# A change to a kernel

A Trainium2 kernel in Tile. Each change is traced through the code before it is run; then its result is given, and at the end why.

## The inputs

From the reference program:

~~~python
D_MODEL = 1024
BATCH = 1
SEQ = 1024
DEPTH = 2
D_INNER = 2 * D_MODEL
N_BRANCH = 4
BRANCH_W = D_INNER // N_BRANCH
HGRN_HEADS = 4
RET_HEADS = 4
RET_DECAY_EXP0 = 5.0
ROPE_BASE = 10000.0
SSM_HEAD_DIM = 64
SSM_HEADS = BRANCH_W // SSM_HEAD_DIM
SSM_GROUPS = 2
SSM_STATE = 128
SSM_CONV = 4
SSM_CONV_CH = BRANCH_W + 2 * SSM_GROUPS * SSM_STATE
SSM_DT_MIN = 0.001
SSM_DT_MAX = 0.1
GLA_HEADS = 4
GLA_KEY_W = BRANCH_W // 2
GLA_LOWRANK = 16
GLA_GATE_TEMP = 16.0
CHUNK = 64
EPS = 1e-6
IN_SPLITS = (
    BRANCH_W, BRANCH_W, BRANCH_W, BRANCH_W,
    BRANCH_W, BRANCH_W, BRANCH_W, BRANCH_W,
    BRANCH_W, SSM_CONV_CH, SSM_HEADS,
    GLA_KEY_W, GLA_KEY_W, BRANCH_W, BRANCH_W, GLA_LOWRANK,
)
IN_PROJ_W = 8 * BRANCH_W + BRANCH_W + SSM_CONV_CH + SSM_HEADS + 2 * GLA_KEY_W + 2 * BRANCH_W + GLA_LOWRANK
kernel_name = 'hybrid_parallel_heads_decoder'
_first_inputs = setup_inputs
_narrow_inputs = setup_inputs
~~~

The reference program's inputs, by name, type and shape:

~~~text
x: float32 [1, 1024, 1024]
c: float32 [1, 1024]
w_ada: float32 [2, 1024, 3072]
b_ada: float32 [2, 3072]
norm_g: float32 [2, 1024]
w_in: float32 [2, 1024, 7192]
hgrn_lb_logits: float32 [2, 512]
hgrn_onorm_g: float32 [2, 512]
ret_onorm_g: float32 [2, 512]
ssm_conv_w: float32 [2, 4, 1024]
ssm_conv_b: float32 [2, 1024]
ssm_dt_bias: float32 [2, 8]
ssm_a_log: float32 [2, 8]
ssm_d: float32 [2, 8]
ssm_norm_g: float32 [2, 512]
gla_w_gk2: float32 [2, 16, 256]
gla_b_gk2: float32 [2, 256]
gla_onorm_g: float32 [2, 512]
w_out: float32 [2, 2048, 1024]
final_g: float32 [1024]
~~~

## The kernel

This version passes the check below. Parts that the changes do not touch are left out, as marked.

~~~python
from collections import deque
from contextlib import ExitStack
import numpy as np
import concourse.bacc as bacc
import concourse.bass as bass
import concourse.tile as tile
from concourse import mybir
from concourse.bass_utils import run_bass_kernel_spmd
F32 = mybir.dt.float32
F32R = mybir.dt.float32r
I32 = mybir.dt.int32
U8 = mybir.dt.uint8
BF16 = mybir.dt.bfloat16
AF = mybir.ActivationFunctionType
ALU = mybir.AluOpType
MUL, ADD, SUB = ALU.mult, ALU.add, ALU.subtract
PSUM = bass.MemoryType.PSUM
P = 128
D = 1024
KT = D // P
L = 1024
NT = L // P
DEPTH = 2
EPS = 1e-6
C = 128
NC = L // C
RSQRT_SEED = 0x5F3759DF
LEVELS = (1, 2, 4, 8, 16)
AQ, AFG, AI, AG = 0, 512, 1024, 1536
RQ, RK, RV, RG = 2048, 2560, 3072, 3584
MZ, MX, MDT = 4096, 4608, 5632
GQ, GK, GV, GG, GLR = 5640, 5896, 6152, 6664, 7176
NDL = 24
F_UNITS, T_UNITS = {}, {}
F_COLS, T_COLS = [], []
def _f(name, col):
    F_UNITS[name] = len(F_COLS)
    F_COLS.append(col)
def _t(name, c0, c1):
    T_UNITS[name] = len(T_COLS)
    T_COLS.append((c0, c1))
# ... lines 42 to 59 left out
COLS, NCOLS = {}, 0
def _col(name, n):
    global NCOLS
    COLS[name] = (NCOLS, n)
    NCOLS += n
# ... lines 65 to 74 left out
ROWS, NROWS = {}, 0
def _row(name, n):
    global NROWS
    ROWS[name] = (NROWS, n)
    NROWS += n
# ... lines 80 to 85 left out
CST, NCST = {}, 0
def _cst(name, n):
    global NCST
    CST[name] = (NCST, n)
    NCST += n
# ... lines 91 to 99 left out
    def put(name, a):
        o, n = CST[name]
        out[:, o : o + n] = np.asarray(a).reshape(P, n)
# ... lines 103 to 117 left out
def level_masks():
    r = np.arange(P) % 32
    parts = [np.broadcast_to((r[:, None] == np.arange(32)[None, :])[:, None, :], (P, NC, 32))]
    for h in LEVELS:
        u = np.arange(16)
        t = (u // h) * 2 * h + h + u % h
        ok = (r[:, None] // (2 * h) == t[None, :] // (2 * h)) & (r[:, None] % (2 * h) < h)
        parts.append(np.broadcast_to(ok[:, None, :], (P, NC, 16)))
    return np.ascontiguousarray(np.concatenate([p.reshape(P, -1) for p in parts], axis=1).astype(np.float32))
def hybrid_trunk(ctx, nc, tc, t_in, out, gamma_c):
    vec, act, gp, pe = nc.vector, nc.scalar, nc.gpsimd, nc.tensor
    SL = 512
    cst = ctx.enter_context(tc.tile_pool(name="cst", bufs=1))
    wp = ctx.enter_context(tc.tile_pool(name="wp", bufs=4))
    big = ctx.enter_context(tc.tile_pool(name="big", bufs=11))
    mid = ctx.enter_context(tc.tile_pool(name="mid", bufs=5))
    yp = ctx.enter_context(tc.tile_pool(name="yp", bufs=4))
    sml = ctx.enter_context(tc.tile_pool(name="sml", bufs=4))
    pp = ctx.enter_context(tc.tile_pool(name="pp", bufs=4, space=PSUM))
    pm = ctx.enter_context(tc.tile_pool(name="pm", bufs=1, space=PSUM))
    seq = [0]
    def nm(s):
        seq[0] += 1
        return f"{s}_{seq[0]}"
    def big_t():
        return big.tile([P, 1024], F32, tag="b4", name=nm("b4"))
    def mid_t(n=512):
        return mid.tile([P, 512], F32, tag="b2", name=nm("b2"))[:, :n]
    def sm_t(tag, n, bufs=4, w=None):
        return sml.tile([P, w or n], F32, tag=tag, bufs=bufs, name=nm(tag))[:, :n]
    def ps_proj():
        return pp.tile([P, 512], F32, tag="pp", name=nm("pp"))
    def ps_mix(tag, bufs=1):
        return pm.tile([P, 512], F32, tag=tag, bufs=bufs, name=nm(tag))
    ready, spare, since = deque(), deque(), [0]
    def fill(ns):
        while ns > 0 and ready:
            try:
                d = next(ready[0])
            except StopIteration:
                ready.popleft()
                continue
            ns -= d
            since[0] += d
            if spare and since[0] >= 2500:
                since[0] = 0
                next(spare[0], None)
    def drain(*gens):
        while any(g in ready for g in gens):
            fill(1)
    def add(gen):
        ready.append(gen)
        return gen
    def run(mix):
        for ns in mix:
            fill(ns)
    cs = cst.tile([P, NCST], F32, name="cs")
    nc.scalar.dma_start(cs, t_in["cst"])
    cols = cst.tile([P, NCOLS], F32, name="cols")
    nc.sync.dma_start(cols, t_in["cols"])
    mk = cst.tile([P, 2 * (NC * 32 + 5 * NC * 16)], U8, name="mk")
    def k_(name, sub=None):
        o, n = CST[name]
        return cs[:, o : o + n]
    def col(name, j=None):
        o, n = COLS[name]
        return cols[:, o : o + n] if j is None else cols[:, o + j : o + j + 1]
    ident, upper, ones = k_("ident"), k_("upper"), k_("ones")
    after_r = cst.tile([P, P], F32R, name="after_r")
    vec.tensor_tensor(after_r, ones, upper, SUB)
    after = after_r.bitcast(F32)
    xs = cst.tile([P, NT, D], F32, name="xs")
    hh = [cst.tile([P, KT, 512], F32R, name=f"hh{i}") for i in range(2)]
    hl = [cst.tile([P, KT, 512], F32R, name=f"hl{i}") for i in range(2)]
    gate_b = cst.tile([P, D], F32, name="gate_b")
    ATs = [cst.tile([P, NC, C], F32, name=f"at{i}") for i in range(2)]
    Ds = cst.tile([P, 2 * NC * 32], F32, name="dg")
# ... lines 195 to 197 left out
    mhalf = cst.tile([P, 8], F32, name="mhalf")
    gp.memset(mhalf, -0.5)
    def rsqrt_of(ss, n, scale, eps):
        t = sm_t("rt", n, w=8)
        gp.tensor_scalar(t, ss, scale, eps, MUL, ADD)
        r = sm_t("ry", n, w=8)
        gp.tensor_tensor(r, t, mhalf[:, 0:n], ALU.pow)
        return r
    def bc(ap, shape):
        return ap.to_broadcast(shape)
    c_act = cst.tile([P, KT], F32, name="c_act")
    act.activation(c_act, col("c"), AF.Silu)
    gs = [cst.tile([P, KT], F32, name=f"gs{i}") for i in range(DEPTH)]
    sh = [cst.tile([P, KT], F32, name=f"sh{i}") for i in range(DEPTH)]
    def ada_sum(l, c0, n, out_):
        acc = big_t()[:, :n]
        out_.append(acc)
        for k in range(KT):
            for c in range(0, n, 512):
                w = wp.tile([P, 512], F32, tag="wa", bufs=1, name=nm("wa"))
                nc.sync.dma_start(w, t_in["w_ada"][l, k * P : (k + 1) * P, c0 + c : c0 + c + 512])
                ada_step(acc[:, c : c + 512], w, k)
                yield
    def ada_step(acc, w, k):
        if k == 0:
            vec.tensor_scalar(acc, w, c_act[:, 0:1], None, MUL)
        else:
            vec.scalar_tensor_tensor(acc, w, c_act[:, k : k + 1], acc, MUL, ADD)
    def columns_of(acc):
        n = acc.shape[1] // P
        ps = ps_mix("sc", 2)
        for j in range(n):
            pe.matmul(ps[:, j : j + 1], acc[:, j * P : (j + 1) * P], ones[:, 0:1], start=True, stop=True)
        return ps[:, 0:n]
    def set_shift(l, sums, k0=0):
        k = slice(k0, k0 + sums.shape[1])
        vec.tensor_tensor(sh[l][:, k], sums, col(("bsh", l))[:, k], ADD)
    def set_scale(l, sums, k0=0):
        k = slice(k0, k0 + sums.shape[1])
        vec.tensor_tensor(gs[l][:, k], sums, col(("bsc", l))[:, k], ADD)
        vec.scalar_tensor_tensor(gs[l][:, k], gs[l][:, k], 1.0, col(("ng", l))[:, k], ADD, MUL)
    def set_gate(l, acc):
        o, n = ROWS[("bg", l)]
        for i in range(2):
            s = slice(i * 512, i * 512 + 512)
            bgr = mid_t()
            nc.sync.dma_start(bgr, t_in["rows"][:, o + i * 512 : o + i * 512 + 512].partition_broadcast(P))
            ps = ps_mix("sc", 2)
            pe.matmul(ps, ones, acc[:, s], start=True, stop=True)
            vec.tensor_tensor(gate_b[:, s], ps, bgr, ADD)
    lb1 = cst.tile([P, 4], F32, name="lb1")
    om1 = cst.tile([P, 4], F32, name="om1")
# ... lines 250 to 262 left out
    def sum_squares(m, ss):
        junk = mid.tile([P, 1024], BF16, tag="b2", name=nm("junk"))
        act.activation(junk, xs[:, m, :], AF.Square, accum_out=ss)
    def squares(ms):
        ss = sm_t("ss", len(ms), w=8)
        for i, m in enumerate(ms):
            sum_squares(m, ss[:, i : i + 1])
        return ss
    def over_rms(ms, ss, engs=(gp,)):
        r = rsqrt_of(ss, len(ms), 1.0 / D, EPS)
        out_ = []
        for i, m in enumerate(ms):
            out_.append(big_t() if m < NT - 1 else gate_b)
            eng = engs[i % len(engs)]
            if eng is act:
                act.activation(out_[i], xs[:, m, :], AF.Copy, scale=r[:, i : i + 1])
            else:
                eng.tensor_scalar(out_[i], xs[:, m, :], r[:, i : i + 1], 0.0, MUL, ADD)
        return out_
    def columns(xr):
        xT = [big_t().rearrange("p (k t) -> p k t", k=2) for _ in range(KT // 2)]
        for j in range(4):
            for q in range(2):
                ps = ps_proj()
                for k in range(4):
                    pe.transpose(ps[:, k * P : (k + 1) * P], xr[j][:, (4 * q + k) * P : (4 * q + k + 1) * P], ident)
                for i in range(2):
                    act.copy(xT[2 * q + i][:, :, j * P : (j + 1) * P],
                             ps[:, 256 * i : 256 * i + 256].rearrange("p (k t) -> p k t", k=2))
        return [xT[k // 2][:, k % 2, :] for k in range(KT)]
    def modulated(l, half, xr=None, xT=None):
        for k in range(KT):
            if xT is not None:
                v = src = xT[k]
            else:
                v, src = mid_t(), ps_mix("sc", 2)
                for j in range(4):
                    pe.transpose(src[:, j * P : (j + 1) * P], xr[j][:, k * P : (k + 1) * P], ident)
            act.activation(v, src, AF.Identity, bias=sh[l][:, k : k + 1], scale=gs[l][:, k : k + 1])
            hi = hh[half][:, k, :]
            act.copy(hi, v)
            (gp if xT is not None and k%2 else vec).tensor_tensor(hl[half][:, k, :], v, hi.bitcast(F32), SUB)
            yield
    def split(raw, n, eng=vec):
        hi = wp.tile([P, SL], F32R, tag="hi", name=nm("whi"))[:, :n]
        lo = wp.tile([P, SL], F32R, tag="lo", name=nm("wlo"))[:, :n]
        act.copy(hi, raw)
        eng.tensor_tensor(lo, raw, hi.bitcast(F32), SUB)
        return hi, lo
    def raw_t(n):
        return wp.tile([P, SL], F32, tag="raw", bufs=2, name=nm("raw"))[:, :n]
    def load_f(l, name, s, eng=vec):
        raw = raw_t(512)
        nc.sync.dma_start(raw, t_in["wf"][l, F_UNITS[name]][:, s * 512 : (s + 1) * 512])
        return split(raw, 512, eng)
    def step_f(w, ps, half, k):
        hi, lo = w
        j = (k % 4) * P
        pe.matmul(ps, hi[:, j : j + P], hh[half][:, k, :], start=(k == 0), stop=False)
        pe.matmul(ps, lo[:, j : j + P], hh[half][:, k, :], start=False, stop=False)
        pe.matmul(ps, hi[:, j : j + P], hl[half][:, k, :], start=False, stop=(k == KT - 1))
    def proj_f(l, name, evac):
        pss = [ps_proj(), ps_proj()]
        for k in range(KT):
            if k % 4 == 0:
                w = load_f(l, name, k // 4)
            for half in range(2):
                step_f(w, pss[half], half, k)
                if k == KT - 1:
                    evac(half, pss[half])
                yield 640
    def first_f(l, names, evacs, order, mods, w, known=(KT, KT), first={}, made=0):
        pss = [[ps_proj(), ps_proj()] for _ in names]
        for n, (half, k) in enumerate(order):
            for f in first.get(n, ()):
                f()
            while made < min(n + 3, len(order)) and order[made][1] < known[order[made][0]]:
                next(mods[order[made][0]])
                made += 1
            for i, name in enumerate(names):
                if (i, k // 4) not in w:
                    w[(i, k // 4)] = load_f(l, name, k // 4)
                step_f(w[(i, k // 4)], pss[i][half], half, k)
                if k == KT - 1:
                    evacs[i](half, pss[i][half])
    def proj_t(l, name, evac):
        src = t_in["wt"][l, T_UNITS[name]]
        pss = [ps_proj() for _ in range(4)]
        for s in range(4):
            raw = raw_t(512)
            nc.sync.dma_start(raw, src[:, s * 512 : (s + 1) * 512])
            hi, lo = split(raw, 512)
            for k in (2 * s, 2 * s + 1):
                j = (k % 2) * 256
                for m in range(NT):
                    o = pss[m // 2][:, (m % 2) * 256 : (m % 2) * 256 + 256]
                    hhi = hh[m // 4][:, k, (m % 4) * P : (m % 4) * P + P]
                    hlo = hl[m // 4][:, k, (m % 4) * P : (m % 4) * P + P]
                    pe.matmul(o, hhi, hi[:, j : j + 256], start=(k == 0 and m % 2 == 0), stop=False,
                              skip_group_check=True)
                    pe.matmul(o, hhi, lo[:, j : j + 256], start=False, stop=False, skip_group_check=True)
                    pe.matmul(o, hlo, hi[:, j : j + 256], start=False, stop=(k == KT - 1), skip_group_check=True)
                    if k == KT - 1 and m % 2:
                        evac(m // 2, pss[m // 2].rearrange("p (m c) -> p m c", m=2))
                    yield 320
    def proj_t_wide(l, name, evac, extra):
        src = t_in["wt"][l, T_UNITS[name]].rearrange("p (k c) -> p k c", k=KT)
        sx = t_in["wdl"][l].rearrange("p (k c) -> p k c", k=KT)
        W = 256 + NDL
        sl = []
        for k0 in (0, 3, 6):
            n = min(3, KT - k0)
            raw = big_t()[:, : n * W]
            r3 = raw.rearrange("p (k c) -> p k c", k=n)
            nc.sync.dma_start(r3[:, :, 0:256], src[:, k0 : k0 + n, :])
            nc.sync.dma_start(r3[:, :, 256:W], sx[:, k0 : k0 + n, :])
            hi = big.tile([P, 1024], F32R, tag="b4", name=nm("whi"))[:, : n * W]
            lo = big.tile([P, 1024], F32R, tag="b4", name=nm("wlo"))[:, : n * W]
            act.copy(hi, raw)
            vec.tensor_tensor(lo, raw, hi.bitcast(F32), SUB)
            sl.append((hi, lo))
        yield 0
        for half in range(2):
            pss = [ps_proj() for _ in range(4)]
            for k in range(KT):
                hi, lo = sl[k // 3]
                j = (k % 3) * W
                for q in range(4):
                    o = pss[q][:, :W]
                    hhi = hh[half][:, k, q * P : (q + 1) * P]
                    hlo = hl[half][:, k, q * P : (q + 1) * P]
                    pe.matmul(o, hhi, hi[:, j : j + W], start=(k == 0), stop=False)
                    pe.matmul(o, hhi, lo[:, j : j + W], start=False, stop=False)
                    pe.matmul(o, hlo, hi[:, j : j + W], start=False, stop=(k == KT - 1))
                    if k == KT - 1:
                        evac(half * 4 + q, pss[q][:, 0:256])
                        extra(half * 4 + q, pss[q][:, 256:W])
                    yield 350
    yT = {}
    outs, live = deque(), [0]
    def to_feature_major(l, y, kt, half, apart=False):
# ... lines 404 to 408 left out
        ps = ps_mix("sc", 2)
        for c in range(4):
            pe.transpose(ps[:, c * P : (c + 1) * P], y[:, c, :], ident)
        if apart:
            b = big.tile([P, 1024], F32R, tag="b4", name=nm("y"))
            hi, lo = b[:, 0:512], b[:, 512:1024]
        else:
            hi = yp.tile([P, 512], F32R, tag="yh", name=nm("yh"))
            lo = yp.tile([P, 512], F32R, tag="yl", name=nm("yl"))
        g = col(("on", l), kt)
        act.activation(hi, ps, AF.Copy, scale=g)
        vec.scalar_tensor_tensor(lo, ps, g, hi.bitcast(F32), MUL, SUB)
        yT[(l, kt, half)] = (hi, lo)
    def head_norm_gate(po, gt, half, eps):
        ss = sm_t("ss", 4, w=8)
        for c in range(4):
            junk = sml.tile([P, 256], BF16, tag="junk", bufs=1, name=nm("junk"))[:, :P]
            act.activation(junk, po[:, c, :], AF.Square, accum_out=ss[:, c : c + 1])
        r = rsqrt_of(ss, 4, 1.0 / P, eps)
        y = mid_t().rearrange("p (c v) -> p c v", c=4)
        for c in range(4):
            vec.scalar_tensor_tensor(y[:, c, :], po[:, c, :], r[:, c : c + 1], gt[:, half * 4 + c, :], MUL, MUL)
        return y
    def vector_scores(Q, Kt, f, nh, tiles, Dg, decay):
        seg = Q[0].shape[2]
        def q_at(s0, n):
            return Q[s0 // seg][:, :, s0 % seg : s0 % seg + n]
        def split2(a, h):
            return a.rearrange("p e (b two h) -> p e b two h", two=2, h=h)
        ps = ps_mix("sc", 2)
        w = nh * 32
        for c in range(NC):
            for j in range(4):
                s0 = c * C + 32 * j
                pe.matmul(ps[32 * j : 32 * j + 32, c * w : c * w + w], Kt[:, s0 : s0 + 32], q_at(s0, 32),
                          start=True, stop=True)
        for i, q in enumerate(Q):
            vec.tensor_tensor(q, q, bc(f[:, i * seg : (i + 1) * seg].unsqueeze(1), [P, nh, seg]), MUL)
        vec.copy_predicated(Dg, mk[:, 0 : NC * w], ps[:, 0 : NC * w])
        T = f
        T2 = mid_t()
        rest = mid_t()
        off = 0
        yield 1300 + 700 * nh
        for li, h in enumerate((1, 2, 4, 8, 16, 32, 64)):
# ... lines 454 to 495 left out
            T = Tn
# ... lines 497 to 520 left out
    def keys_token_major(Kt, half, ke):
        ps = ps_mix("sc", 2)
        for i in range(4):
            c = half * 4 + i
            pe.transpose(ps[:, i * P : (i + 1) * P], Kt[:, c * C : (c + 1) * C], ident)
        act.copy(ke, ps.rearrange("p (c d) -> p c d", c=4))
    def scan(l, kt, AT, q_at, ke_at, v, gt, decay, eps, apart=False, between=None):
        S = None
        y = [None, None]
        for half in range(2):
# ... lines 531 to 541 left out
            for i, c in enumerate(cs_):
                if S is not None:
                    pe.matmul(po[:, i, :], q_at(c), S, start=False, stop=True, skip_group_check=True)
                if c < NC - 1:
# ... lines 546 to 550 left out
                    S = Sn
# ... lines 552 to 563 left out
        def ev_q(half, ps):
            if half == 0:
                u["Q"] = big_t()
            q = u["Q"][:, half * 512 : half * 512 + 512]
            if h > 0:
                act.activation(q, ps, AF.Silu)
            else:
                act.activation(q, ps, AF.Sigmoid)
                vec.tensor_tensor(q, q, ps, MUL)
        def ev_f(half, ps):
            if half == 0:
                u["f"], u["K"] = big_t(), big_t()
            s = slice(half * 512, half * 512 + 512)
            act.activation(u["f"][:, s], ps, AF.Sigmoid)
            act.activation(u["K"][:, s], ps, AF.Sigmoid, scale=-1.0)
            if l > 0:
                vec.tensor_scalar(u["f"][:, s], u["f"][:, s], om1[:, h : h + 1], lb1[:, h : h + 1], MUL, ADD)
                vec.tensor_scalar(u["K"][:, s], u["K"][:, s], om1[:, h : h + 1], None, MUL)
        return [("aq", h), ("af", h)], [ev_q, ev_f]
    def hgrn_vg_wide(l, h, u, dl):
        def ev(m, ps):
            if m == 0:
                u["v"], u["g"] = vg_tiles()
            act.copy(u["v"][:, m, :], ps[:, 0:128])
            act.activation(u["g"][:, m, :], ps[:, 128:256], AF.Silu)
        yield from proj_t_wide(l, ("a", h), ev, lambda m, ps: act.copy(dl[:, m, :], ps))
    def hgrn_proj(l, h, u):
        for name, ev in zip(*hgrn_f(l, h, u)):
            yield from proj_f(l, name, ev)
        yield from vg_proj(l, ("a", h), u)
    def vg_tiles():
        return (big_t().rearrange("p (m c) -> p m c", m=NT), big_t().rearrange("p (m c) -> p m c", m=NT))
    def vg_proj(l, name, u):
        def ev(j, ps):
            if j == 0:
                u["v"], u["g"] = vg_tiles()
            vec.tensor_copy(u["v"][:, 2 * j : 2 * j + 2, :], ps[:, :, 0:128])
            act.activation(u["g"][:, 2 * j : 2 * j + 2, :], ps[:, :, 128:256], AF.Silu)
        yield from proj_t(l, name, ev)
    def hgrn_scores(l, h, u):
        u["T"] = []
        yield from vector_scores([u["Q"].unsqueeze(1)], u["K"], u["f"], 1, [ATs[h % 2]],
                                 Ds[:, (h % 2) * NC * 32 : (h % 2 + 1) * NC * 32], u["T"])
    def hgrn_scan(l, h, u):
        AT, Q, Kt, T = ATs[h % 2], u["Q"], u["K"], u["T"]
        ke = [mid_t().rearrange("p (c d) -> p c d", c=4) for _ in range(2)]
        for half in range(2):
            keys_token_major(Kt, half, ke[half])
        yield 200
        yield from scan(l, h, AT, lambda c: Q[:, c * C : (c + 1) * C], lambda c: ke[c // 4][:, c % 4, :],
                        u["v"], u["g"], lambda c: T[0][:, c : c + 1], EPS)
    def gla_gates(l, dl, wg, fs):
        lrT = []
        for half in range(2):
            ps = ps_mix("sc", 2)
            for i in range(4):
                pe.transpose(ps[0:16, i * P : (i + 1) * P], dl[:, half * 4 + i, 8:24], ident)
            lrT.append(mid_t()[0:16, :])
            act.copy(lrT[half], ps[0:16, :])
        yield 900
        mn = []
        nb = sm_t("nb", 2, bufs=1)
        vec.tensor_scalar(nb, col(("bgk", l)), -1.0, None, MUL)
        for p in range(2):
# ... lines 628 to 631 left out
            for half in range(2):
                s = slice(half * 512, half * 512 + 512)
                ps = ps_mix("sc", 2)
                pe.matmul(ps, wg[:, p * P : (p + 1) * P], lrT[half], start=True, stop=True)
                vec.tensor_scalar(m_[:, s], ps, b, 0.0, ADD, ALU.min)
                vec.scalar_tensor_tensor(f[:, s], m_[:, s], 2.0, ps, MUL, SUB)
                yield 700
        for p, f in enumerate(fs):
            act.activation(f, f, AF.Exp, bias=nb[:, p : p + 1])
        for f in fs:
            act.activation(f, f, AF.Ln, bias=1.0)
        for f, m_ in zip(fs, mn):
            vec.tensor_tensor(f, m_, f, SUB)
        for f in fs:
            act.activation(f, f, AF.Exp, scale=1.0 / 16.0)
        yield 8000
    def gla_qk(l, p, u):
        def ev_q(half, ps):
            if half == 0:
                u["Q"] = [big_t().rearrange("p (e t) -> p e t", e=2) for _ in range(2)]
                for q in u["Q"]:
                    gp.memset(q[64:128, 0, :], 0.0)
                    gp.memset(q[0:64, 1, :], 0.0)
            act.copy(u["Q"][half][0:64, 0, :], ps[0:64, :])
            act.copy(u["Q"][half][64:128, 1, :], ps[64:128, :])
        def ev_k(half, ps):
            if half == 0:
                u["K"] = big_t()
            act.copy(u["K"][:, half * 512 : half * 512 + 512], ps)
        yield from proj_f(l, ("gq", p), ev_q)
        yield from proj_f(l, ("gk", p), ev_k)
    def gla_scores(l, u):
        u["T"] = []
        yield from vector_scores(u["Q"], u["K"], u["f"], 2, ATs, Ds, u["T"])
        ke = u["ke"] = big_t().rearrange("p (c d) -> p c d", c=NC)
        for half in range(2):
            keys_token_major(u["K"], half, ke[:, half * 4 : half * 4 + 4, :])
        yield 200
    def gla_scan(l, p, e, u, w):
        yield from scan(l, 12 + 2 * p + e, ATs[e], lambda c: u["Q"][c // 4][:, e, (c % 4) * C : (c % 4 + 1) * C],
                        lambda c: u["ke"][:, c, :], w["v"], w["g"], lambda c: u["T"][0][:, c : c + 1], 64.0 * EPS)
    def ret_tables():
        rt = big_t()
        nc.sync.dma_start(rt, t_in["rot"])
        return (rt[:, 0:512].rearrange("p (m d) -> p m d", m=NT), rt[:, 512:1024].rearrange("p (m d) -> p m d", m=NT))
    def ret_qk(l, h, tables, u):
        if not tables:
            tables.extend(ret_tables())
        cos, sin = tables
        def ev(j, ps):
            if j == 0:
                u["q"], u["k"] = vg_tiles()
            ms_ = slice(2 * j, 2 * j + 2)
            c2 = cos[:, ms_, :]
            s2 = sin[:, ms_, :]
            for qk, o in (("q", 0), ("k", 128)):
                act.copy(u[qk][:, ms_, :], ps[:, :, o : o + 128])
            for qk in ("q", "k"):
                x1, x2 = u[qk][:, ms_, 0:64], u[qk][:, ms_, 64:128]
                t = mid_t().rearrange("p (i m d) -> p i m d", i=4, m=2)
                vec.tensor_tensor(t[:, 0], x1, c2, MUL)
                vec.tensor_tensor(t[:, 1], x2, s2, MUL)
                vec.tensor_tensor(t[:, 2], x1, s2, MUL)
                vec.tensor_tensor(t[:, 3], x2, c2, MUL)
                gp.tensor_tensor(u[qk][:, ms_, 0:64], t[:, 0], t[:, 1], SUB)
                gp.tensor_tensor(u[qk][:, ms_, 64:128], t[:, 2], t[:, 3], ADD)
        yield from proj_t(l, ("rqk", h), ev)
    def ret_mix(l, h, u, between=None):
        AT = ATs[h % 2]
        QT, KTt = big_t(), big_t()
        for half in range(2):
            for src, dst, tag in ((u["q"], QT, "sc"), (u["k"], KTt, ("ms", "po")[half])):
                ps = ps_mix(tag, 2 if tag == "sc" else 1)
                for i in range(4):
                    pe.transpose(ps[:, i * P : (i + 1) * P], src[:, half * 4 + i, :], ident)
                act.copy(dst[:, half * 512 : half * 512 + 512], ps)
        o, _ = CST["rke"]
        vec.tensor_scalar(u["k"], u["k"], cs[:, o + h : o + h + 1], None, MUL)
        ke = u["k"]
        o, _ = CST["rmask"]
        rm = cs[:, o + h * P : o + (h + 1) * P]
        oe, _ = CST["reps"]
        yield 1200
        for half in range(2):
            ps = ps_mix("sc", 2)
            for i in range(4):
                c = half * 4 + i
                pe.matmul(ps[:, i * P : (i + 1) * P], KTt[:, c * C : (c + 1) * C], QT[:, c * C : (c + 1) * C],
                          start=True, stop=True)
            vec.tensor_tensor(AT[:, half * 4 : half * 4 + 4, :], ps.rearrange("p (c t) -> p c t", c=4),
                              bc(rm.unsqueeze(1), [P, 4, P]), MUL)
            yield 200
        yield 600
        yield from scan(l, 4 + h, AT, lambda c: QT[:, c * C : (c + 1) * C], lambda c: ke[:, c, :], u["v"], u["g"],
                        lambda c: gamma_c[h], cs[:, oe + h : oe + h + 1], h >= 2, between)
    def ssd_steps(l, dl, st):
        def rowb(name, n):
            t = sm_t("rb" + str(name[0]), n, bufs=1)
            o, _ = ROWS[name]
            nc.sync.dma_start(t, t_in["rows"][:, o : o + n].partition_broadcast(P))
            return t
        def t64(tag):
            return sm_t(tag, 64, bufs=1)
        dtb, al, dsk = rowb(("dtb", l), 8), rowb(("alog", l), 8), rowb(("dsk", l), 8)
        act.activation(al, al, AF.Exp)
        tmp = mid_t()
        v, e, q, r = (tmp[:, 64 * i : 64 * i + 64] for i in range(4))
        v3 = v.rearrange("p (c h) -> p c h", c=NC)
        vec.tensor_tensor(v3, dl[:, :, 0:8], bc(dtb.unsqueeze(1), [P, NC, 8]), ADD)
        vec.scalar_tensor_tensor(e, v, -1.0, v, MUL, ALU.max)
        act.activation(e, e, AF.Exp, scale=-1.0)
        vec.tensor_scalar(q, e, 2.0, None, ADD)
        vec.reciprocal(q, q)
        vec.tensor_tensor(e, e, q, MUL)
        vec.tensor_tensor(q, e, e, MUL)
        vec.tensor_scalar(r, q, 2.0 / 17.0, 2.0 / 15.0, MUL, ADD)
        for n in (13, 11, 9, 7, 5, 3, 1):
            vec.tensor_tensor(r, r, q, MUL)
            vec.tensor_scalar(r, r, 2.0 / n, None, ADD)
        vec.tensor_tensor(r, r, e, MUL)
        dt = t64("dt")
        vec.scalar_tensor_tensor(dt, v, 0.0, r, ALU.max, ADD)
        la = tmp[:, 256:320]
        vec.scalar_tensor_tensor(la.rearrange("p (c h) -> p c h", c=NC), dt.rearrange("p (c h) -> p c h", c=NC), -1.0,
                                 bc(al.unsqueeze(1), [P, NC, 8]), MUL, MUL)
        yield 12000
        ps = ps_mix("ms")
# ... lines 759 to 763 left out
        lah = sml.tile([P, 64], F32R, tag="lah", bufs=1, name=nm("lah"))
        vec.tensor_copy(lah, la)
        lal = t64("lal")
        vec.tensor_tensor(lal, la, lah.bitcast(F32), SUB)
        w = t64("dw")
        vec.tensor_tensor(w, ex[:, 64:128], dt, MUL)
        def v3_(a):
            return a.rearrange("p (c h) -> p c h", c=NC)
        st.update(dt=v3_(dt), la=(v3_(lah.bitcast(F32)), v3_(lal)), ec=v3_(ex[:, 0:64]), w=v3_(w),
                  dec=v3_(ex[:, 128:192]), dsk=dsk)
    def conv(l, ch, u, name):
        o, _ = COLS[("cw", l)]
        w = [cols[:, o + ch * 4 + j : o + ch * 4 + j + 1] for j in range(4)]
        t = []
        def ev(half, ps):
            if half == 0:
                t.append(big_t())
                u[name] = big_t()
            raw, acc = t[0], u[name]
            s = slice(half * 512, half * 512 + 512)
            act.copy(raw[:, s], ps)
            act.activation(acc[:, s], ps, AF.Identity, bias=col(("cb", l), ch), scale=w[3])
            if half == 1:
                for d in (1, 2, 3):
                    vec.scalar_tensor_tensor(acc[:, d:], raw[:, : L - d], w[3 - d], acc[:, d:], MUL, ADD)
                act.activation(acc, acc, AF.Silu)
        return ev
    def to_token_major(u, src, name):
        dst = big_t()
        for half in range(2):
            ps = ps_proj()
            for i in range(4):
                c = half * 4 + i
                pe.transpose(ps[:, i * P : (i + 1) * P], u[src][:, c * C : (c + 1) * C], ident)
            act.copy(dst[:, half * 512 : half * 512 + 512], ps)
            yield 430
        u[name] = dst.rearrange("p (c d) -> p c d", c=NC)
    def ssd_bc(l, g, u):
        yield from proj_f(l, ("mb", g), conv(l, 4 + g, u, "B"))
        yield from proj_f(l, ("mc", g), conv(l, 6 + g, u, "C"))
    def ssd_xz(l, g, u):
        yield from proj_f(l, ("mx", g, 0), conv(l, 2 * g, u, "f0"))
        yield from to_token_major(u, "B", "Bt")
        yield from proj_f(l, ("mx", g, 1), conv(l, 2 * g + 1, u, "f1"))
        yield from to_token_major(u, "f0", "x0")
        def ev(j, ps):
            if j == 0:
                u["z"] = vg_tiles()
            for i in range(2):
                act.activation(u["z"][i][:, 2 * j : 2 * j + 2, :], ps[:, :, i * 128 : i * 128 + 128], AF.Silu)
        yield from proj_t(l, ("mz", g), ev)
        yield from to_token_major(u, "f1", "x1")
    def ssd_mix(l, g, u, st, between):
# ... lines 817 to 819 left out
        def scores(half):
            ps = ps_mix("sc", 2)
            for i in range(4):
                c = half * 4 + i
                pe.matmul(ps[:, i * P : (i + 1) * P], u["B"][:, c * C : (c + 1) * C], u["C"][:, c * C : (c + 1) * C],
                          start=True, stop=True)
            M[half] = mid_t().rearrange("p (c t) -> p c t", c=4)
            vec.tensor_tensor(M[half], ps.rearrange("p (c t) -> p c t", c=4), bc(upper.unsqueeze(1), [P, 4, P]), MUL)
        def factors(c):
            lvs = []
            for part in st["la"]:
                lv = mid.tile([P, 512], F32R, tag="b2", name=nm("lv"))
                gp.tensor_tensor(lv.rearrange("p (h t) -> p h t", h=4), bc(upper.unsqueeze(1), [P, 4, P]),
                                 bc(part[:, c, hs].unsqueeze(2), [P, 4, P]), MUL)
                lvs.append(lv)
            return lvs
        def decays(c, lvs):
            pl = ps_mix("sc", 2)
            for i_, lv in enumerate(lvs):
                pe.matmul(pl, after_r, lv, start=(i_ == 0), stop=(i_ == 1))
            A = mid_t().rearrange("p (h t) -> p h t", h=4)
            act.activation(A, pl.rearrange("p (h t) -> p h t", h=4), AF.Exp)
            vec.tensor_tensor(A, A, bc(M[c // 4][:, c % 4, :].unsqueeze(1), [P, 4, P]), MUL)
            return A
        def weighted(c):
# ... lines 845 to 847 left out
            for dst, by in ((xdt, "dt"), (xw, "w"), (xd, "dsk")):
                for j in range(2):
                    if dst is None:
                        continue
                    hj = slice(4 * g + 2 * j, 4 * g + 2 * j + 2)
                    sc_ = st[by][:, hj] if by == "dsk" else st[by][:, c, hj]
                    gp.tensor_tensor(dst[:, j * 128 : j * 128 + 128].rearrange("p (h d) -> p h d", h=2),
                                     x[j][:, c, :].rearrange("p (h d) -> p h d", h=2),
                                     bc(sc_.unsqueeze(2), [P, 2, 64]), MUL)
            return xdt, xw, xd
        S = None
# ... lines 859 to 867 left out
        for c in range(NC):
# ... lines 869 to 889 left out
            if c < NC - 1:
# ... lines 891 to 895 left out
                else:
                    vec.tensor_tensor(Sn.rearrange("p (h d) -> p h d", h=4), S.rearrange("p (h d) -> p h d", h=4),
                                      bc(st["dec"][:, c, hs].unsqueeze(2), [P, 4, 64]), MUL)
                    vec.tensor_tensor(Sn, Sn, pk[:, 0:256], ADD)
            yc = y[half][:, i * 256 : i * 256 + 256]
            vec.tensor_tensor(yc, po[:, 0:256], xd, ADD)
            if S is not None:
                yi = sm_t("s1", 256, bufs=5)
                vec.tensor_tensor(yi.rearrange("p (h d) -> p h d", h=4),
                                  po[:, 256:512].rearrange("p (h d) -> p h d", h=4),
                                  bc(st["ec"][:, c, hs].unsqueeze(2), [P, 4, 64]), MUL)
                vec.tensor_tensor(yc, yc, yi, ADD)
            if c < NC - 1:
                S = Sn
# ... lines 910 to 912 left out
            junk = sml.tile([P, 256], BF16, tag="junk", bufs=1, name=nm("junk"))
            act.activation(junk, yc, AF.Square, accum_out=ss[half][:, i : i + 1])
            yield 1500
            if i == 3:
                r = rsqrt_of(ss[half], 4, 1.0 / 256.0, EPS)
                for j in range(2):
                    yield 5500 if j == 0 else 1000
                    yn = y[half].rearrange("p (c e d) -> p c e d", c=4, e=2)[:, :, j, :]
                    for i_ in range(4):
                        vec.tensor_scalar(yn[:, i_, :], yn[:, i_, :], r[:, i_ : i_ + 1], None, MUL)
                    yield 1500
                    to_feature_major(l, yn, 8 + 2 * g + j, half)
    def out_w(l, kts, nh):
        w = []
        for kt in kts:
            raw = raw_t(512)
            nc.sync.dma_start(raw, t_in["w_out"][l, kt * P : (kt + 1) * P, nh * 512 : (nh + 1) * 512])
            gp.tensor_tensor(raw, raw, gate_b[:, nh * 512 : (nh + 1) * 512], MUL)
            w.append(split(raw, 512))
        return w
    def out_unit(l, kts, w, m, nh):
        ps = ps_proj()
        n = 0
        o = (m % 4) * P
        for kt, (hi, lo) in zip(kts, w):
            yh, yl = yT[(l, kt, m // 4)]
            for a, b in ((yh, hi), (yh, lo), (yl, hi)):
                pe.matmul(ps, a[:, o : o + P], b, start=(n == 0), stop=(n == 3 * len(kts) - 1))
                n += 1
            if n < 3 * len(kts):
                yield 640
        xv = xs[:, m, nh * 512 : (nh + 1) * 512]
        vec.tensor_tensor(xv, xv, ps, ADD)
        yield 640
    def out_proj(l, kts):
        for nh in range(2):
            w = out_w(l, kts, nh)
            for m in range(NT):
                yield from out_unit(l, kts, w, m, nh)
    def out_tiles(l, kts, w, ms, after):
        if not w:
            w.extend(out_w(l, kts, nh) for nh in range(2))
        for m in ms:
            for nh in range(2):
                for ns in out_unit(l, kts, w[nh], m, nh):
                    yield ns
                after(m, nh)
    fin = {}
    def final_gain():
        if "fg" not in fin:
            fin["fg"] = big_t()
            o, n = ROWS["fg"]
            nc.sync.dma_start(fin["fg"], t_in["rows"][:, o : o + n].partition_broadcast(P))
        return fin["fg"]
    def scaled_squares(xv, ss):
        junk = mid.tile([P, 1024], BF16, tag="b2", name=nm("junk"))[:, : xv.shape[1]]
        act.activation(junk, xv, AF.Square, scale=D ** -0.5, accum_out=ss)
    def final_scale(m, r):
        yo = big_t()
        vec.scalar_tensor_tensor(yo, xs[:, m, :], r, final_gain(), MUL, MUL)
        nc.sync.dma_start(out[m * P : (m + 1) * P, :], yo)
    def final_rms(t, more):
        r = sm_t("ry", 1, w=8)
        gp.tensor_scalar(r, t, more, None, ADD)
        gp.tensor_tensor(r, r, mhalf[:, 0:1], ALU.pow)
        return r
    def final_after(m, nh):
        s = slice(nh * 512, nh * 512 + 512)
        if m < NT - 1:
            if nh:
# ... lines 983 to 994 left out
        if nh == 0:
            fin["t"] = sm_t("rt", 1, w=8)
            gp.tensor_scalar(fin["t"], ss, EPS, None, ADD)
            return
        final_scale(m - 1, fin["r"])
        r = final_rms(ss, fin["t"])
        vec.tensor_scalar(y[:, 0:512], y[:, 0:512], r, None, MUL)
        act.activation(y[:, 512:D], y[:, 512:D], AF.Copy, scale=r)
        nc.sync.dma_start(out[m * P : (m + 1) * P, 0:512], y[:, 0:512])
        nc.scalar.dma_start(out[m * P : (m + 1) * P, 512:D], y[:, 512:D])
    start = tc.manual_schedule(engines={nc.sync.engine})
    start.__enter__()
    dls = [cst.tile([P, NT, NDL], F32, tag="dl", name=f"dl{l}") for l in range(DEPTH)]
    u, w0, acc, known = {}, {}, {}, [0, 0]
    names, evacs = hgrn_f(0, 0, u)
    def ada_piece(i, n=2 * P):
        acc[i] = mid_t(2 * n)
        for k in range(KT):
            w = yp.tile([P, 512], F32, tag=("yh", "yl")[k % 2], name=nm("wa"))
            nc.sync.dma_start(w.rearrange("p (j c) -> p j c", j=2),
                              t_in["w_ada"][0, k * P : (k + 1) * P, 0 : 2 * D]
                              .rearrange("p (j c) -> p j c", j=2)[:, :, i * n : i * n + n])
            ada_step(acc[i], w, k)
            if k == KT - 1 and i < 2:
                for j, name in enumerate(names):
                    w0[(j, i)] = load_f(0, name, i, gp)
            yield
    def ada_set(i):
        a = acc[i]
        sums = columns_of(a[:, 256:512]), columns_of(a[:, 0:256])
        set_scale(0, sums[0], 2 * i)
        set_shift(0, sums[1], 2 * i)
        for half in range(2):
            known[half] += 2
    ada = iter([])
    def ada_steps(n):
        for _ in range(n):
            next(ada, None)
    def all_pieces():
        for i in range(KT // 2):
            yield from ada_piece(i)
    ada = all_pieces()
    for m in range(NT):
# ... lines 1038 to 1048 left out
    def mod(half):
        yield from modulated(0, half, None, xT[half])
    def load_masks():
        mk32 = big_t()[:, : NC * 32 + 5 * NC * 16]
        nc.sync.dma_start(mk32, t_in["masks"])
        o = 0
        for n in (NC * 32,) + 5 * (NC * 16,):
            vec.tensor_copy(mk[:, 2 * o : 2 * o + 2 * n].rearrange("p (e n) -> p e n", e=2),
                            bc(mk32[:, o : o + n].unsqueeze(1), [P, 2, n]))
            o += n
    wide = hgrn_vg_wide(0, 0, u, dls[0])
    order = [(half, k) for i in range(0, KT, 2) for half in range(2) for k in (i, i + 1)]
    hooks = {n: [lambda: ada_steps(2)] for n in range(1, len(order) + 1)}
    hooks[0] = []
    for i in range(1, KT // 2):
# ... lines 1064 to 1068 left out
    lower_bounds()
    def add_out(l, kts):
        outs.append(add(out_proj(l, kts)))
    for l in range(DEPTH):
        more = l + 1 < DEPTH
        dl = dls[l]
        wg = cst.tile([16, 256], F32, tag="wg", name=f"wg{l}")
        st = {}
        p = add(wide)
        fill(2600)
        run(hgrn_scores(l, 0, u))
        drain(p)
        nc.sync.dma_start(wg, t_in["w_gk2"][l])
        steps = ssd_steps(l, dl, st)
        next(steps)
        sums_of = {}
        for h in range(4):
            nu, acc = {}, []
            if h == 0:
                spare.append(ada_sum(l, 2 * D, D, acc))
            elif h < 3 and more:
                spare.append(ada_sum(l + 1, D * (h - 1), D, acc))
            if h == 2:
                add_out(l, (0, 1))
            if h < 3:
                p = add(hgrn_proj(l, h + 1, nu))
            else:
                p = add(gla_qk(l, 0, nu))
                pv = add(vg_proj(l, ("g", 0), nu))
            if h > 0:
                run(hgrn_scores(l, h, u))
# ... lines 1100 to 1104 left out
            if spare:
                for _ in spare.popleft():
                    pass
                sums_of[h] = acc[0]
            u = nu
        for _ in steps:
            pass
        fs = []
        for p in range(2):
            drain(pv)
            if p == 0:
                add_out(l, (2, 3))
            w1 = {}
            pv = add(vg_proj(l, ("g", 2 * p + 1), w1))
            if p == 0:
                run(gla_gates(l, dl, wg, fs))
            else:
                add_out(l, (12, 13))
            nu = {}
            pq = add(gla_qk(l, 1, nu) if p == 0 else ssd_bc(l, 0, nu))
            u["f"] = fs[p]
            run(gla_scores(l, u))
            run(gla_scan(l, p, 0, u, u))
            drain(pv)
            if p == 0:
                pv = add(vg_proj(l, ("g", 2), nu))
            run(gla_scan(l, p, 1, u, w1))
            drain(pq)
            u = nu
        def more_x(u_):
            px.append(add(ssd_xz(l, 1, u_)))
        for g in range(2):
            if g == 0:
                px = [add(ssd_xz(l, g, u))]
            drain(px.pop())
            nu = {}
            if g == 0:
                add_out(l, (14, 15))
                p = add(ssd_bc(l, 1, nu))
            else:
                add_out(l, (8, 9))
                tables = []
                add(ret_qk(l, 0, tables, nu))
                p = add(vg_proj(l, ("rvg", 0), nu))
            run(ssd_mix(l, g, u, st, lambda: more_x(nu) if g == 0 else None))
            drain(p)
            u = nu
        for h in range(3):
            nu = {}
            if h == 0:
                add_out(l, (10, 11))
            add(ret_qk(l, h + 1, tables, nu))
            p = add(vg_proj(l, ("rvg", h + 1), nu))
            run(ret_mix(l, h, u))
            drain(p)
            u = nu
        add_out(l, (4, 5))
        last, xr = [], []
        def next_norm(m, nh):
            if m % 2 and nh:
                xr.extend(over_rms((m - 1, m), squares((m - 1, m))))
            if (m, nh) in ((6, 1), (7, 0)):
                if not mods:
                    mods.append(modulated(l + 1, 0, xr))
                next(mods[0])
        mods = []
        tail = next_norm if more else final_after
        run(ret_mix(l, 3, u, lambda: outs.append(add(out_tiles(l, (6, 7), last, range(4), tail)))))
        drain(outs.pop())
        drain(add(out_tiles(l, (6, 7), last, range(4, NT), tail)))
        live[0] = 0
        outs.clear()
        if more:
            u = {}
            wide = hgrn_vg_wide(l + 1, 0, u, dls[l + 1])
            first_f(l + 1, *hgrn_f(l + 1, 0, u), [(half, k) for half in range(2) for k in range(KT)],
                    [mods[0], modulated(l + 1, 1, xr[4:8])], {}, made=2)
def kernel(**inputs):
    a = {k: np.asarray(v) for k, v in inputs.items()}
    w = a["w_in"].reshape(DEPTH, KT, P, -1).transpose(0, 2, 1, 3)
    wf = np.stack([w[:, :, :, c : c + 128] for c in F_COLS], axis=1)
    wt = np.stack([np.concatenate([w[:, :, :, c0 : c0 + 128], w[:, :, :, c1 : c1 + 128]], axis=3)
                   for c0, c1 in T_COLS], axis=1)
    wdl = np.concatenate([w[:, :, :, MDT : MDT + 8], w[:, :, :, GLR : GLR + 16]], axis=3)
    cols = np.zeros((P, NCOLS), np.float32)
    def put(name, v):
        o, n = COLS[name]
        cols[:, o : o + n] = v.reshape(P, n)
    def by_part(v):
        return v.reshape(-1, P).T
# ... lines 1195 to 1197 left out
    def putr(name, v):
        o, n = ROWS[name]
        rows[0, o : o + n] = v
# ... lines 1201 to 1215 left out
    arrays = {
        "x": np.ascontiguousarray(a["x"][0]),
        "wf": np.ascontiguousarray(wf).reshape(DEPTH, len(F_COLS), P, KT * 128),
        "wt": np.ascontiguousarray(wt).reshape(DEPTH, len(T_COLS), P, KT * 256),
        "wdl": np.ascontiguousarray(wdl).reshape(DEPTH, P, KT * NDL),
        "w_ada": np.ascontiguousarray(a["w_ada"]),
# ... lines 1222 to 1228 left out
    }
    nc = bacc.Bacc("TRN2", target_bir_lowering=False, num_devices=1, dynamic_dma_scratch_size=1024)
    t_in = {n: nc.dram_tensor(f"in_{n}", v.shape, mybir.dt.from_np(v.dtype), kind="ExternalInput").ap()
            for n, v in arrays.items()}
    out = nc.dram_tensor("out", (L, D), F32, kind="ExternalOutput").ap()
    with tile.TileContext(nc) as tc, ExitStack() as ctx:
        ctx.enter_context(tc.manual_schedule(engines={nc.tensor.engine}))
        hybrid_trunk(ctx, nc, tc, t_in, out, gamma_c)
    r = run_bass_kernel_spmd(nc, [{f"in_{n}": v for n, v in arrays.items()}], core_ids=[0])
    return np.asarray(r.results[0]["out"]).reshape(1, L, D)
~~~

## The check

Each version is built for the chip and then run in the instruction-level simulator with its race detector on. The run must end, and the outputs must be finite and agree with the reference within bounds. A version can fail by a data race, a semaphore race, a deadlock, NaN or inf, wrong values, a read of memory that it has not written, or a refusal by the build. The simulator fills memory that was never written with NaN and refuses most reads of bytes that still belong to an earlier tile. Tile gives a tile its slot at its first write; tiles of one tag take their slots in the order in which the code first writes them, while other ready work may be reordered; a deadlock over slots is found when the kernel is built.

## Change 1, to the kernel above

~~~diff
--- before.py
+++ after.py
@@ -365,6 +365,25 @@
                     if k == KT - 1 and m % 2:
                         evac(m // 2, pss[m // 2].rearrange("p (m c) -> p m c", m=2))
                     yield 320
+    def proj_pair(l, names, evac):
+        src = t_in["wt"][l]
+        for half in range(2):
+            pss = [ps_proj() for _ in range(4)]
+            for k in range(KT):
+                raw = raw_t(512)
+                for i, name in enumerate(names):
+                    nc.sync.dma_start(raw[:, i * 256 : i * 256 + 256],
+                                      src[T_UNITS[name]][:, k * 256 : k * 256 + 256])
+                hi, lo = split(raw, 512)
+                for m in range(4):
+                    hhi = hh[half][:, k, m * P : m * P + P]
+                    hlo = hl[half][:, k, m * P : m * P + P]
+                    pe.matmul(pss[m], hhi, hi, start=(k == 0), stop=False)
+                    pe.matmul(pss[m], hhi, lo, start=False, stop=False)
+                    pe.matmul(pss[m], hlo, hi, start=False, stop=(k == KT - 1))
+                    if k == KT - 1:
+                        evac(4 * half + m, pss[m])
+                    yield 690
     def proj_t_wide(l, name, evac, extra):
         src = t_in["wt"][l, T_UNITS[name]].rearrange("p (k c) -> p k c", k=KT)
         sx = t_in["wdl"][l].rearrange("p (k c) -> p k c", k=KT)
@@ -674,28 +693,27 @@
         rt = big_t()
         nc.sync.dma_start(rt, t_in["rot"])
         return (rt[:, 0:512].rearrange("p (m d) -> p m d", m=NT), rt[:, 512:1024].rearrange("p (m d) -> p m d", m=NT))
-    def ret_qk(l, h, tables, u):
+    def ret_proj(l, h, tables, u):
         if not tables:
             tables.extend(ret_tables())
-        cos, sin = tables
-        def ev(j, ps):
-            if j == 0:
+        def ev(m, ps):
+            if m == 0:
                 u["q"], u["k"] = vg_tiles()
-            ms_ = slice(2 * j, 2 * j + 2)
-            c2 = cos[:, ms_, :]
-            s2 = sin[:, ms_, :]
-            for qk, o in (("q", 0), ("k", 128)):
-                act.copy(u[qk][:, ms_, :], ps[:, :, o : o + 128])
-            for qk in ("q", "k"):
-                x1, x2 = u[qk][:, ms_, 0:64], u[qk][:, ms_, 64:128]
-                t = mid_t().rearrange("p (i m d) -> p i m d", i=4, m=2)
-                vec.tensor_tensor(t[:, 0], x1, c2, MUL)
-                vec.tensor_tensor(t[:, 1], x2, s2, MUL)
-                vec.tensor_tensor(t[:, 2], x1, s2, MUL)
-                vec.tensor_tensor(t[:, 3], x2, c2, MUL)
-                gp.tensor_tensor(u[qk][:, ms_, 0:64], t[:, 0], t[:, 1], SUB)
-                gp.tensor_tensor(u[qk][:, ms_, 64:128], t[:, 2], t[:, 3], ADD)
-        yield from proj_t(l, ("rqk", h), ev)
+                u["v"], u["g"] = vg_tiles()
+            act.copy(u["q"][:, m, :], ps[:, 0:128])
+            vec.tensor_copy(u["k"][:, m, :], ps[:, 128:256])
+            vec.tensor_copy(u["v"][:, m, :], ps[:, 256:384])
+            act.activation(u["g"][:, m, :], ps[:, 384:512], AF.Silu)
+            if m % 4 == 3:
+                ms_ = slice(m - 3, m + 1)
+                for qk in ("q", "k"):
+                    x = u[qk][:, ms_, :].rearrange("p m (e d) -> p m e d", e=2)
+                    tc_, ts = (mid_t().rearrange("p (m e d) -> p m e d", m=4, e=2) for _ in range(2))
+                    for t, by in ((tc_, tables[0]), (ts, tables[1])):
+                        vec.tensor_tensor(t, x, bc(by[:, ms_, :].unsqueeze(2), [P, 4, 2, 64]), MUL)
+                    gp.tensor_tensor(x[:, :, 0, :], tc_[:, :, 0, :], ts[:, :, 1, :], SUB)
+                    gp.tensor_tensor(x[:, :, 1, :], ts[:, :, 0, :], tc_[:, :, 1, :], ADD)
+        yield from proj_pair(l, (("rqk", h), ("rvg", h)), ev)
     def ret_mix(l, h, u, between=None):
         AT = ATs[h % 2]
         QT, KTt = big_t(), big_t()
@@ -705,13 +723,13 @@
                 for i in range(4):
                     pe.transpose(ps[:, i * P : (i + 1) * P], src[:, half * 4 + i, :], ident)
                 act.copy(dst[:, half * 512 : half * 512 + 512], ps)
+            yield 1500
         o, _ = CST["rke"]
         vec.tensor_scalar(u["k"], u["k"], cs[:, o + h : o + h + 1], None, MUL)
         ke = u["k"]
         o, _ = CST["rmask"]
         rm = cs[:, o + h * P : o + (h + 1) * P]
         oe, _ = CST["reps"]
-        yield 1200
         for half in range(2):
             ps = ps_mix("sc", 2)
             for i in range(4):
@@ -1144,21 +1162,22 @@
             else:
                 add_out(l, (8, 9))
                 tables = []
-                add(ret_qk(l, 0, tables, nu))
-                p = add(vg_proj(l, ("rvg", 0), nu))
+                p = add(ret_proj(l, 0, tables, nu))
             run(ssd_mix(l, g, u, st, lambda: more_x(nu) if g == 0 else None))
             drain(p)
             u = nu
+        add_out(l, (10, 11))
+        fill(5000)
         for h in range(3):
             nu = {}
-            if h == 0:
-                add_out(l, (10, 11))
-            add(ret_qk(l, h + 1, tables, nu))
-            p = add(vg_proj(l, ("rvg", h + 1), nu))
+            p = ret_proj(l, h + 1, tables, nu)
+            ready.appendleft(p)
             run(ret_mix(l, h, u))
+            if h == 1:
+                add_out(l, (4, 5))
             drain(p)
+            fill(5000)
             u = nu
-        add_out(l, (4, 5))
         last, xr = [], []
         def next_norm(m, nh):
             if m % 2 and nh:
~~~

### Trace

1. Hunks in order.
 - `proj_pair`: per half, four `pp` banks of 512 columns. Per k, it takes one `raw` tile filled by two DMAs, one `hi` and one `lo`, and it yields 690 per (half, k, m).
 - `ret_proj` replaces `ret_qk` and the `rvg` projection. It takes four `b4` tiles at m = 0, and per four m two `b2` tiles for each of q and k.
 - `ret_mix`: `yield 1200` goes and `yield 1500` comes once per half of the transposes.
 - Driver: one `add(ret_proj(...))` replaces two generators in the g = 1 branch. `add_out(l, (10, 11))` and `fill(5000)` come before the head loop. Inside it are `ready.appendleft(p)`, `add_out(l, (4, 5))` at h = 1 and `fill(5000)` after `drain(p)`.

2. Weight layout. `wt` is reshaped to `(DEPTH, units, P, KT * 256)`, so `[:, k * 256 : k * 256 + 256]` is block k of a unit. Columns 0–255 of `raw` come from `rqk` and 256–511 from `rvg`. Both halves are written before `split(raw, 512)` reads them. This closes.

3. Matmul legality. The output is `[128, 512]` F32, which is 2048 bytes, one bank, within the limit the Trainium skill's PSUM page gives for one matmul. `start=(k == 0)` clears only that tile's bank, since each m has its own. Three matmuls for each of eight k make one closed group. This closes.

4. Rotary values. `x` is `[P, 4, 2, 64]`; `tables[i][:, ms_, :]` is `[P, 4, 64]`, unsqueezed and broadcast over e. The results are x1·cos − x2·sin and x1·sin + x2·cos, the same as the removed lines. All four products are formed before GpSimd overwrites `x`, and Tile orders that read-before-write. The GpSimd operands are in SBUF only; the PSUM reads are on act and vec. This closes. `b2` use is two tiles per q or k out of five slots, each pair freed by its two GpSimd instructions.

5. `b4` slots in the head loop. There are rt (1), the current q, k, v, g (4), `QT` and `KTt` (2), and the next four: 11 of 11. q is free after its transposes. For h = 2 the `apart` tiles add two, while q and `KTt` have ended: 1 + 3 + 1 + 4 + 2 = 11. The g = 1 overlap with `ssd_mix` depends partly on left-out lines and stays undecided.

6. `hi`/`lo` slots with a paused `out_proj`. `out_w` with two kts holds two of four slots in each tag. `proj_pair` needs one pair per k, and two remain. This closes.

7. `pp` slots with a paused `out_proj`. Before the change every generator ran from `ready[0]` to its end before the next. `appendleft` now puts `ret_proj` in front of a started `out_proj`. Is one `pp` tile open at that moment? `out_unit` takes `ps = ps_proj()`, issues three matmuls, yields 640, issues three more, adds into `xs`, and yields 640. An odd number of steps leaves `ps` open; an even number leaves none.

8. First trip, h = 0. After the g = 1 `drain(p)`, p was the last entry, so `ready` is empty. `add_out(l, (10, 11))` and `fill(5000)` follow: 7 × 640 = 4480 leaves 520, and the eighth step ends it. Eight steps are four whole units. `appendleft(p)` then finds all `pp` tiles closed once their adds end. This trip closes.

9. h = 0 later. `to_feature_major` has left-out lines, which presumably decide when an `outs` entry is drained. If (10, 11) is drained there, `ret_proj(1)` at the left runs out first, then `out_proj`, and `ready` is empty. `fill(5000)` then does nothing. If it is not drained there, the count of step 10 applies already at h = 1.

10. h = 1. `ready` is `[ret_proj(2)]`. After `run(ret_mix(...))`, `add_out(l, (4, 5))` makes it `[ret_proj(2), out(4,5)]`. `drain(p)` calls `fill(1)` while p is in `ready`. The call in which p raises `StopIteration` does `ready.popleft()` and `continue` with ns still 1, so it runs one step of `out(4,5)`. That step opens unit m = 0: three matmuls done, three to come. `fill(5000)` adds eight steps. The total is nine: four closed units, and a fifth, m = 4, open.

11. This needs p still queued when `drain(p)` starts. `ret_proj` is 2 × 8 × 4 = 64 steps of 690, 44160 in all. The printed yields of `ret_mix` before the scan give 2 × 1500 + 2 × 200 + 600 = 4000. The scan would have to yield about 40000 more to exhaust p inside `run`. The `scan` yields are left out, so this is not proven. For scale, the printed yields of `ssd_mix` are 8 × 1500 plus 2 × (5500 + 1000 + 2 × 1500), 31000 in all. A shorter scan leaves p queued. If p were exhausted early, the step count would be eight and no tile would be open.

12. h = 2 with nine steps done. `ready.appendleft(p)` puts `ret_proj(3)` ahead. Its k = 0 matmuls first write `pss[0]`, `pss[1]`, `pss[2]` and `pss[3]`. Together with the open `ps` that is five live tiles of tag `pp`, which has `bufs=4`. `pss[0..2]` are not released before k = 7 and its evacuation. `ps` is not released until its last three matmuls and the `xv` add. Those matmuls stand after the whole of `ret_proj(3)`.

13. Could the matmuls of `ps` be reordered forward? `kernel` enters `tc.manual_schedule(engines={nc.tensor.engine})`, so the tensor queue keeps the order in which the code writes. The first matmul into `pss[3]` waits for a slot that only a later matmul of the same queue can free. No other engine can release it, so this is a cycle over slots.

14. The remaining place, `add_out(l, (4, 5))` ahead of `ret_mix(2)`: the `yT` entries for kt 4 and 5 are both written by the end of `run(ret_mix(...))` at h = 1, so `out_unit` finds its keys. This closes.

15. Weighing: the operands, layouts and rotary values hold. The one fault found is the open `out_unit` accumulation overtaken by a generator that needs all four `pp` slots. It is met at build time if `ret_proj(2)` outlasts `ret_mix` at h = 1, which the printed yields make likely. The forecast is a deadlock over PSUM slots.

Verdict before the run: it deadlocks (chance of passing: 25 in 100).

### Result

The version deadlocked.

~~~text
DeadlockException: Deadlock detected!
Tile wa_1929_11936 (needed by I-11937, InstDMACopy from kernel.py::218) is waiting for a slot of tag 'wa' of pool 'wp' (bufs=1); all of that tag's slots are held by wa_1926_11911.
Tile whi_1632_10195 (needed by I-10197, InstTensorCopy from kernel.py::309) is waiting for a slot of tag 'hi' of pool 'wp' (bufs=4); all of that tag's slots are held by whi_1603_10064, whi_1606_10071, whi_1622_10132, whi_1627_10163.
Tile raw_1643_10251 (needed by I-10252, InstDMACopy from kernel.py::375) is waiting for a slot of tag 'raw' of pool 'wp' (bufs=2); all of that tag's slots are held by raw_1631_10192, raw_1636_10221.
Tile pp_1620_10128 (needed by I-10157, InstMatmult from kernel.py::381) is waiting for a slot of tag 'pp' of pool 'pp' (bufs=4); all of that tag's slots are held by pp_1612_10107, pp_1617_10125, pp_1618_10126, pp_1619_10127.
If the tiles on a line above must be live at the same time, raise bufs= for their tag or give some of them another tag.
  line 1253, in kernel: with tile.TileContext(nc) as tc, ExitStack() as ctx:
~~~

## Trying a fix

Steps 10 and 12 found it, at h = 2: pp_1612 is the open fifth unit of out(4,5), after whi_1603 and whi_1606; pp_1617 to pp_1619 are pss[0..2], pp_1620 is pss[3]. A repair can close that unit before appendleft; doing so locally keeps earlier interleaving.

~~~diff
--- before.py
+++ after.py
@@ -419,5 +419,5 @@
                     yield 350
     yT = {}
-    outs, live = deque(), [0]
+    outs, live, part = deque(), [0], [0]
     def to_feature_major(l, y, kt, half, apart=False):
         if not apart:
@@ -959,7 +959,9 @@
                 n += 1
             if n < 3 * len(kts):
+                part[0] = 1
                 yield 640
         xv = xs[:, m, nh * 512 : (nh + 1) * 512]
         vec.tensor_tensor(xv, xv, ps, ADD)
+        part[0] = 0
         yield 640
     def out_proj(l, kts):
@@ -1172,4 +1174,6 @@
             nu = {}
             p = ret_proj(l, h + 1, tables, nu)
+            while part[0]:
+                fill(1)
             ready.appendleft(p)
             run(ret_mix(l, h, u))
~~~

The tenth step of out(4,5) now finishes unit m = 4 before ret_proj(3) goes in front, so all four pp slots can be freed. Two hi and two lo slots remain beside the paused weights. The b4 count at h = 2 and h = 3 reaches 11 of 11, the tightest place the deadlock may have hidden. Left-out scan lines add some doubt, but the same generators got through h = 0 and h = 1. Chance of passing: 77 in 100.

The patched version passed the check.

The pass confirms that closing the open unit before `appendleft` is enough, and that no later slot fault was hidden; the patched version was not run on a chip. The patch cures the fault for the check. It gives up only the pause inside that one unit and keeps the change and the other mid-unit yields. The printed lines show no other `appendleft`. The forecast's `b4` count of 11 at h = 3 is not shown: step 5 counts h = 2.

## Why change 1 failed

The rule, from the code and the message: a tensor queue in written order must not wait for a slot whose release needs a later matmul of that same queue. `manual_schedule` sets that order. Before the change `ready` was only appended to, so a started generator ended before the next one began, and the yield inside `out_unit` was harmless.

On a chip. The build stops while the instructions are being ordered, so no program exists and nothing reaches a chip.

The trace in hindsight. Steps 7, 10, 12 and 13 decided it, and they hold: nine steps, the fifth unit open, five live tiles against four slots, and a queue in written order. The tile names confirm the count.

Step 11 rested on the left-out yields of `scan`, and step 9 on left-out lines of `to_feature_major`. The message bears out that p was still queued at `drain(p)` for h = 1. It also bears out that (10, 11) had finished: otherwise 8 + 1 + 8 = 17 steps would have left the first unit after its second `out_w` open before `ret_proj(2)`, with a tile numbered two after the second `hi`, but pp_1612 is six after whi_1606, which is the fifth unit. The `b4` overlap with `ssd_mix`, left undecided in step 5, is settled by the pass of the patched version.

To carry over. When a change lets one generator overtake a started one on an engine kept in written order, check at each yield which pool slots the paused one holds, and count its steps, including the one that `drain` takes after popping. Add those slots to the overtaker's peak need against `bufs`.
